# A change to a kernel

A Trainium2 kernel in raw Bass. Each change is traced through the code before it is run; then its result is given, and at the end why.

## The inputs

From the reference program:

~~~python
D_MODEL = 1024
BATCH = 1
SEQ = 256
DEPTH = 1
GRID_W = 64
D_MIX = D_MODEL
HEAD_DIM = 64
N_Q_HEADS = 8
N_KV_HEADS = 2
GQA_GROUP = N_Q_HEADS // N_KV_HEADS
ATTN_W = N_Q_HEADS * HEAD_DIM
KV_W = N_KV_HEADS * HEAD_DIM
LRU_W = D_MIX - ATTN_W
LRU_BLOCKS = 8
LRU_BW = LRU_W // LRU_BLOCKS
LRU_C = 8.0
CONV_W = 4
CONV_PAD_L = 2
ROPE_THETA = 10000.0
ROPE_HALF = HEAD_DIM // 2
Q_BLOCK = 128
N_EXPERTS = 32
TOP_K = 4
D_FF = D_MODEL
SWIGLU_ALPHA = 1.702
SWIGLU_LIMIT = 7.0
MOE_BLOCK = 256
NORM_EPS = 1e-5
IN_W = ATTN_W + 2 * KV_W + 2 * LRU_W
DEPTH_2 = 2
MEM_LEN = 256
N_EVEN = (DEPTH_2 + 1) // 2
N_ODD = DEPTH_2 // 2
EPS = 1e-6
A_HEADS = 4
A_WIDTH = D_MODEL // 2
HEAD_DIM_2 = A_WIDTH // A_HEADS
IDX_HEADS = 16
IDX_DIM = 64
TOPK_MAX = 256
ROPE_THETA_2 = 500000.0
POOL_WINDOWS = (2, 4, 8, 16)
B_WIDTH = D_MODEL - A_WIDTH
POOL_GROUP = B_WIDTH // len(POOL_WINDOWS)
AB_SIZES = (A_WIDTH, A_WIDTH, A_WIDTH, B_WIDTH, IDX_HEADS * IDX_DIM, IDX_HEADS, IDX_DIM)
C_HEADS = 4
def setup_inputs(seed=0):
    out = dict(first_inputs(seed))
    for name, value in second_inputs(seed + 1).items():
        if name != "x":
            out[name + "_2"] = value
    return out
def setup_inputs(seed=0):
    import zlib
    import numpy as np
    out = dict(_drawn_inputs(seed))
    spreads = {}
    factors = {'b_gate': 7.039,
     'b_up': 8.0,
     'b_down': 6.932,
     'norm_cross_2': 8.0,
     'norm_mem_2': 5.876,
     'a_q_norm_2': 8.0,
     'a_k_norm_2': 8.0,
     'conv_b_in_2': 5.544,
     'conv_dw_b_2': 3.117,
     'conv_ln_b_2': 6.406,
     'cross_q_norm_2': 8.0,
     'cross_k_norm_2': 8.0}
    for name, (base, spread) in spreads.items():
        noise = np.random.default_rng([zlib.crc32(name.encode()), seed]).standard_normal(out[name].shape)
        drawn = base * np.exp(spread * noise) if base else spread * noise
        out[name] = __import__('jax').numpy.asarray(drawn.astype(out[name].dtype))
    for name, factor in factors.items():
        out[name] = (out[name] * factor).astype(out[name].dtype)
    return out
~~~

## The kernel

This version passes the check below. Parts that the changes do not touch are left out, as marked.

~~~python
from contextlib import ExitStack
import numpy as np
import concourse.bass as bass
from concourse import mybir
F32 = mybir.dt.float32
I32 = mybir.dt.int32
ALU = mybir.AluOpType
ACT = mybir.ActivationFunctionType
AX = mybir.AxisListType.X
P = 128
T = 256
D = 1024
C = D // P
UNIT = 2048
RING = 12
E = 32
# ... lines 17 to 21 left out
TAPS = 31
ROUNDS = 64 // 8
# ... lines 24 to 33 stand in the diff
for _name, _n in PLAN:
    AT[_name] = N_UNITS
    N_UNITS += _n
HELD = 8
EARLY = AT["w_out"]
# ... lines 39 to 71 left out
SCALED = {0: 0, 2: 1, 3: 2, 4: 3, 5: 4, 6: 5, 7: 6}
# ... lines 73 to 79 left out
class Chain:
    def __init__(self, eng, sem, offset=0):
        self.eng, self.sem, self.offset, self.n = eng, sem, offset, 0
    def mark(self, ins):
        ins.then_inc(self.sem, 1)
        self.n += 1
# ... lines 86 to 90 left out
def build(nc, x, mem, stream, vecs, tables, moe_b, b_down, w_router, b_router, mem_kv, out):
    with ExitStack() as ctx:
# ... lines 93 to 96 left out
        ring = sb("ring", [P, RING, UNIT])
        xT = sb("xT", [P, C, T])
        xn = sb("xn", [P, C, T])
        xg = sb("xg", [P, C, T])
# ... lines 101 to 107 left out
        tsq = sb("tsq", [P, 2, 512])
# ... lines 109 to 125 left out
        ksum = sb("ksum", [P, 16])
        flag = sb("flag", [P, 1], I32)
        load = sb("load", [P, E], I32)
        PS = [ctx.enter_context(nc.psum_tensor(f"bank{i}", [P, 512], F32)) for i in range(8)]
        def V(name, i=0, n=1):
            return vec[:, VAT[name] + i:VAT[name] + i + n]
        def tb(name):
            return tab[:, TAT[name]:TAT[name] + dict(TABLES)[name]]
# ... lines 134 to 141 left out
        def two(bank):
            return PS[bank][:, :].rearrange("p (a t) -> p a t", a=2)
# ... lines 144 to 167 left out
        G = reg(7680, 2, E + 1)
# ... lines 169 to 195 left out
        ckn = [reg(4096, 8, T), reg(8192, 8, T)]
        cvt = [reg(6144, 2, D), reg(10240, 2, D)]
        cqn = [reg(8192, 8, T), reg(0, 8, T)]
        co = [reg(10240, 8, T), reg(2048, 8, T)]
        rmem = reg(12304, T)
# ... lines 201 to 208 stand in the diff
        hp = reg(0, 8, 286)
# ... lines 210 to 216 stand in the diff
        hstd = [std[:, :], prob[:, 0, :, :].rearrange("p b t -> p (b t)"), prob[:, 1, 0, :]]
        landed = [sem(f"landed{s}") for s in range(RING)]
        names = """x_loaded consts_loaded router_loaded mem_loaded bd_loaded pads_ready units_done
            sq_ready stat_mm std_ready xn_ready res_ready dve_chain act_chain
# ... lines 221 to 223 left out
            score_mm nmax_ready exp_done probs_ready pT_mm pT_ready o_mm o_ready
            osq_ready ostat_mm ostd_ready mixed_ready cv_mm
            rout_mm lg_ready gex_ready mask_ready cnt_mm flag_ready tok_mm tok_ready
            gt_mm gt_ready moe_mm xmoe_ready
# ... lines 228 to 234 stand in the diff
        moe_sem_names = """sel_ready selT_mm selT_ready xs_mm xs_ready y_mm y_ready scat_mm chain chain2 passed
            g_mm g_ready u_mm u_ready tg_mm tu_mm sig_in sig_ready h_ready
            g_mm2 g_ready2 u_mm2 u_ready2 tg_mm2 tu_mm2 sig_in2 sig_ready2 h_ready2""".split()
        M = {n: sem(f"moe_{n}") for n in moe_sem_names}
# ... lines 239 to 241 left out
        def _(sp):
            for dst, src in ((vec, vecs), (xT, x)):
                sp.dma_start(dst[:], src).then_inc(S["x_loaded"], 16)
            sp.dma_start(tab[:, TAT["ident"]:TAT["ones"] + P], tables[:, TAT["ident"]:TAT["ones"] + P])\
                .then_inc(S["x_loaded"], 16)
            for u in range(HELD):
                if u == 2:
                    for lo, hi in ((0, TAT["ident"]), (TAT["ones"] + P, NT)):
                        sp.dma_start(tab[:, lo:hi], tables[:, lo:hi]).then_inc(S["consts_loaded"], 16)
                if u == 4:
                    sp.dma_start(ring[:, HELD, :], mem).then_inc(S["mem_loaded"], 16)
                sp.dma_start(ring[:, u, :], stream[u]).then_inc(landed[u], 16)
            for dst, src in ((wr, w_router), (br, b_router), (mbias, moe_b)):
# ... lines 255 to 262 stand in the diff
                sp.dma_start(ring[:, slot_of(u), :], stream[u]).then_inc(landed[slot_of(u)], 16)
            turns = (N_UNITS - EARLY) // RING
            with sp.Fori(1, turns) as i:
                for s in range(RING):
                    sp.wait_ge(S["units_done"], i * RING + (EARLY + s - RING + 1))
                    sp.dma_start(ring[:, s, :], stream[i * RING + (EARLY + s)]).then_inc(landed[s], 16)
            for u in range(EARLY + turns * RING, N_UNITS):
                sp.wait_ge(S["units_done"], u - RING + 1)
                sp.dma_start(ring[:, slot_of(u), :], stream[u]).then_inc(landed[slot_of(u)], 16)
            for j in range(4):
                sp.wait_ge(S["res_ready"], 4 * 6 + j + 1)
                sp.dma_start(out[:, 2 * j:2 * j + 2, :], xT[:, 2 * j:2 * j + 2, :]).then_inc(S["out_stored"], 16)
            sp.wait_ge(S["out_stored"], 64)
        @block.gpsimd
        def _(pool):
            pool.memset(lxp[:, :, 0:2], 0.0).then_inc(S["pads_ready"], 1)
            pool.memset(lxp[:, :, 258:260], 0.0).then_inc(S["pads_ready"], 1)
# ... lines 280 to 291 stand in the diff
            pool.memset(key[:, :, E:E + 1], -1.0)
# ... lines 293 to 296 left out
            pool.memset(up[:, :, 0:16], 0.0).then_inc(S["pads_ready"], 1)
# ... lines 298 to 308 stand in the diff
                return ring[:, slot_of(u), t * P:t * P + n]
            def await_unit(u):
                pe.wait_ge(landed[slot_of(u)], 16 * loads_of(u))
            def stationary(u, dst, rhs, ready=None, after=None):
                await_unit(u)
                for m in range(2):
                    for k in range(C):
                        if ready is not None and m == 0:
                            pe.wait_ge(ready[0], ready[1] + k // ready[2] + 1)
                        mm = pe.matmul(dst[:, m, :], tile(u, m * C + k), rhs[:, k, :], start=(k == 0),
                                       stop=(k == C - 1))
                        if after is not None and (m, k) in after:
                            after[m, k]()
                mm.then_inc(S["units_done"], 1)
# ... lines 323 to 337 left out
            def spread(n):
                pe.wait_ge(S["std_ready"], DEVS[n] + (4 if n == 2 else 2))
                for bank, src in ((4, nst), (7, nst2)) if n == 2 else ((stat_bank(n), nst),):
                    for b in range(2):
                        mm = pe.matmul(PS[bank][:, b * P:(b + 1) * P], src[:, b:b + 1].broadcast_to((P, P)),
                                       tb("ident"), start=True, stop=True)
# ... lines 344 to 352 stand in the diff
                        pe.wait_ge(S["exp_done"], a - 1)
                    score(a, two(2 + a % 2)).then_inc(S["score_mm"], 1)
                def outputs(a):
                    pe.wait_ge(S["probs_ready"], a + 1)
                    if a >= 2:
                        pe.wait_ge(S["pT_ready"], a - 1)
                    bank = two(6 + a % 2)
                    for kb in range(2):
                        for b in range(2):
                            mm = pe.transpose(bank[:, kb, b * P:(b + 1) * P],
                                              prob[:, a % 2, b, kb * P:(kb + 1) * P], tb("ident"))
                    mm.then_inc(S["pT_mm"], 1)
                    if a + 2 < first + count:
                        scores(a + 2)
                    pe.wait_ge(S["pT_ready"], a + 1)
                    if a >= 2:
                        pe.wait_ge(S["o_ready"], a - 1)
                    if fill_sum:
                        fill_sum(a)
                    output(a, two(4 + a % 2)).then_inc(S["o_mm"], 1)
                scores(first)
                scores(first + 1)
                for a in range(first, first + count):
                    if fill:
                        fill(a)
                    outputs(a)
# ... lines 379 to 422 left out
            mm.then_inc(S["units_done"], 1)
            def values(l, i, bank):
                b, hf = i // 2, i % 2
                for k in range(C):
# ... lines 427 to 435 stand in the diff
                    elif k == C - 1:
                        mm.then_inc(S["cv_mm"], 1)
            pe.wait_ge(S["qsq_ready"], 3)
            pe.matmul(PS[4][:, 0:T], tb("heads"), tsq[:, 0, 0:T], start=True, stop=True)\
                .then_inc(S["hstat_mm"], 1)
# ... lines 441 to 477 stand in the diff
                    mm = pe.matmul(bank[:, b, :], qg[:, a % 4, b * P:(b + 1) * P], kz[:, a // 4, :],
                                   start=True, stop=True)
                return mm
            def output1(a, bank):
                for kb in range(2):
# ... lines 483 to 512 stand in the diff
            stat(1)
# ... lines 514 to 757 left out
            pe.wait_ge(S["o_ready"], 12)
            output_linear(AT["ab_out"], mix)
            def cross(l):
                cq, c_o = AT[f"cq{l}"], AT[f"co{l}"]
                for j in range(4):
                    if j >= 2:
                        pe.wait_ge(S["cq_raw"], 4 * l + j - 1)
                    if j == 0:
                        first_unit(cross_norm(l), cq, two(0))
                    else:
                        stationary(cq + j, two(j % 2), xn, normed(cross_norm(l)) if j == 1 else None)
# ... lines 769 to 775 stand in the diff
                    for b in range(2):
                        for c in range(2):
                            mm = pe.matmul(bank[:, b, :], cqn[l][:, 2 * h + c, b * P:(b + 1) * P],
                                           ckn[l][:, 2 * h + c, :], start=(c == 0), stop=(c == 1))
# ... lines 780 to 788 left out
                pe.wait_ge(S["o_ready"], 16 + 4 * l)
# ... lines 790 to 798 left out
            def ffn(l):
                first, n = AT[f"ffn{l}"], cross_norm(l) + 1
# ... lines 801 to 814 left out
            def down(l, g, at):
# ... lines 816 to 826 left out
                mm.then_inc(S["units_done"], 1)
            cross(0)
            ffn(0)
            for j in range(8):
# ... lines 831 to 834 left out
                else:
                    stationary(AT["conv_in"] + j, two(j % 4), xn, normed(5) if j == 1 else None)
            for i, c in enumerate(ON_PE):
                pe.wait_ge(S["hp_ready"], c + 1)
                for t in range(TAPS):
                    pe.wait_ge(S["diag_ready"], i * TAPS + t + 1)
# ... lines 841 to 859 stand in the diff
        @block.scalar
        def _(act):
            chain = Chain(act, S["act_chain"])
            def f(out_, in_, fn, **kw):
                return act.activation(out_, in_, fn, **kw)
            def squares(n, j):
# ... lines 866 to 869 left out
                else:
                    act.wait_ge(S["res_ready"], 4 * RES[n] + j + 1)
                f(sq[:, 2 * j:2 * j + 2, :], xT[:, 2 * j:2 * j + 2, :], ACT.Square).then_inc(S["sq_ready"], 1)
            def deviation(n, eps):
                act.wait_ge(S["stat_mm"], STATS[n] + 1)
                f(nst[:, :], PS[stat_bank(n)][:, 0:2], ACT.Sqrt, scale=1.0 / D, bias=V(eps)).then_inc(S["std_ready"], 1)
# ... lines 876 to 885 left out
            def heads(first, count, scale, src, evacuate, fill=None, fill_sum=None):
                def exps(a):
                    act.wait_ge(S["nmax_ready"], a + 1)
                    if a >= 2:
                        act.wait_ge(S["pT_mm"], a - 1)
                        act.wait_ge(S["probs_ready"], a - 1)
                    for b in range(2):
                        at = 2 * (a % 4) + b
                        e_ = f(prob[:, a % 2, b, :], src(a)[:, b, :], ACT.Exp,
                               scale=rq[:, at:at + 1] if scale is rq else scale,
                               bias=small[:, 2 * (a % 2) + b:2 * (a % 2) + b + 1],
                               accum_out=small[:, 4 + 2 * (a % 2) + b:5 + 2 * (a % 2) + b])
                    e_.then_inc(S["exp_done"], 1)
                exps(first)
                for a in range(first, first + count):
                    if a + 1 < first + count:
                        exps(a + 1)
                    if fill:
                        fill(a)
                    act.wait_ge(S["pT_mm"], a + 1)
                    if a >= 2:
                        act.wait_ge(S["o_mm"], a - 1)
                    f(pT[:, a % 2, :, :], two(6 + a % 2), ACT.Copy).then_inc(S["pT_ready"], 1)
                    act.wait_ge(S["o_mm"], a + 1)
                    if fill_sum:
                        fill_sum(a)
                    evacuate(a, two(4 + a % 2)).then_inc(S["o_ready"], 1)
# ... lines 913 to 926 left out
            for n in range(8):
                d, kind, j = n // 4, (n // 2) % 2, n % 2
# ... lines 929 to 932 left out
                for c in range(2):
                    ch = 2 * j + c
                    last = f((ii if kind else rr)[:, 4 * d + ch, :], two(GATE_BANKS[n])[:, c, :], ACT.Sigmoid,
                             bias=V("lru_b", 8 * kind + 4 * d + ch))
# ... lines 937 to 944 left out
            f(tsq[:, 0, 0:T], PS[5][:, 0:T], ACT.Square).then_inc(S["qsq_ready"], 1)
            f(vt1[:, :, :], PS[5][:, T:2 * T].rearrange("p (a b) -> p a b", a=2), ACT.Copy)
            f(qg[:, 4, :], PS[5][:, 0:T], ACT.Identity, scale=V("gk")).then_inc(S["vk_ready"], 1)
            act.wait_ge(S["rot_mm"], 3)
            f(hstd[2], PS[4][:, 0:T], ACT.Sqrt, scale=1.0 / 64, bias=V("eps6")).then_inc(S["hstd_ready"], 1)
# ... lines 950 to 955 left out
            for n in range(8):
                last = f(rr[:, n, :], rr[:, n, :], ACT.Exp, scale=small[:, 8 + n:9 + n])
            last.then_inc(S["lgsq_ready"], 1)
            def copy_values(l, i, bank):
                if i < 3:
# ... lines 961 to 989 stand in the diff
            f(gtmp[:, :, :], gtmp[:, :, :], ACT.Sigmoid, scale=2.0 * float(np.sqrt(2.0 / np.pi)))\
                .then_inc(S["mult_ready"], 1)
# ... lines 992 to 1006 stand in the diff
            act.wait_ge(S["std_ready"], DEVS[1] + 2)
            for g in range(4):
                act.wait_ge(S["tok_mm"], g + 1)
                f(xtok[:, g // 2, 512 * (g % 2):512 * (g % 2) + 512], PS[6 + g % 2][:, :], ACT.Identity,
                  scale=nst[:, g // 2:g // 2 + 1])\
                    .then_inc(S["tok_ready"], 1)
            act.wait_ge(S["lg_ready"], 2)
            for tk in range(2):
                last = f(exr[:, tk, :], lg[:, tk, 0:E], ACT.Exp, bias=gs[:, tk:tk + 1])
            last.then_inc(S["gex_ready"], 1)
            act.wait_ge(S["gt_mm"], 1)
            f(GT[:, :], PS[4][0:E, 0:T], ACT.Copy).then_inc(S["gt_ready"], 1)
            def copy_xs(n):
                act.wait_ge(M["xs_mm"], n + 1)
                for i in range(2):
                    last = f(xs[:, 4 * i:4 * i + 4, :], PS[4 + i][:, :].rearrange("p (c n) -> p c n", c=4),
# ... lines 1023 to 1113 left out
            def cross(l):
                for j in range(4):
# ... lines 1116 to 1125 left out
                    for c in range(2):
                        last = f(cqn[l][:, 2 * j + c, :], src[:, c, :], ACT.Identity,
                                 scale=V(f"cqg{l}", c))
# ... lines 1129 to 1146 left out
            for j in range(8):
                if j == 0:
                    await_first(5)
                else:
                    act.wait_ge(S["units_done"], AT["conv_in"] + j + 1)
# ... lines 1152 to 1155 left out
            for i, c in enumerate(ON_PE):
                for t in range(TAPS):
# ... lines 1158 to 1160 left out
                    f(diag[:, n % NDIAG, :], tb("ident"), ACT.Copy, scale=V("dw", c * TAPS + t))\
                        .then_inc(S["diag_ready"], 1)
                act.wait_ge(S["dwc_mm"], (i + 1) * TAPS)
# ... lines 1164 to 1176 stand in the diff
            ffn(1)
        @block.vector
        def _(dve):
            chain = Chain(dve, S["dve_chain"])
            link, mark, settle = chain.link, chain.mark, chain.settle
            tt, ts, stt = dve.tensor_tensor, dve.tensor_scalar, dve.scalar_tensor_tensor
            def gains(n, j, gain):
# ... lines 1184 to 1187 left out
                else:
                    dve.wait_ge(S["res_ready"], 4 * RES[n] + j + 1)
                for c in (2 * j, 2 * j + 1):
                    g = gfm[:, c:c + 1] if n == 2 else V(gain, c)
                    ts(xg[:, c, :], xT[:, c, :], g, None, ALU.mult).then_inc(S["xg_ready"], 1)
# ... lines 1193 to 1230 left out
            def heads(first, count, scale, between=None, sparse=False):
                def maxima(a):
                    dve.wait_ge(S["score_mm"], a + 1)
                    bank = two(2 + a % 2)
                    if a - first >= 2:
                        dve.wait_ge(S["exp_done"], a - 1)
                    if a:
                        dve.wait_ge(S["nmax_ready"], a)
                    if sparse:
                        src = tv[:, a % 2, :].rearrange("p (b t) -> p b t", b=2)
                        link(stt(src, bank, scale, pen[:, :, :], ALU.mult, ALU.add))
                        bank = src
                    link(dve.tensor_reduce(mx[:, :], bank, AX, ALU.max))
                    nmax = small[:, 2 * (a % 2):2 * (a % 2) + 2]
                    if scale is rq:
                        at = 2 * (a % 4)
                        stt(nmax, mx[:, :], -1.0, rq[:, at:at + 2], ALU.mult, ALU.mult).then_inc(S["nmax_ready"], 1)
                    else:
                        ts(nmax, mx[:, :], -1.0 if sparse else -scale, None, ALU.mult).then_inc(S["nmax_ready"], 1)
                def divide(a):
                    dve.wait_ge(S["exp_done"], a + 1)
                    if a:
                        dve.wait_ge(S["probs_ready"], a)
                    o = 4 + 2 * (a % 2)
                    link(dve.reciprocal(rs[:, :], small[:, o:o + 2]))
                    tt(prob[:, a % 2, :, :], prob[:, a % 2, :, :], along(rs[:, :], T), ALU.mult)\
                        .then_inc(S["probs_ready"], 1)
                maxima(first)
                for a in range(first, first + count):
                    if a + 1 < first + count:
                        maxima(a + 1)
                    divide(a)
                    if between:
                        between(a)
# ... lines 1265 to 1311 left out
            link(dve.reciprocal(rmem, rmem))
# ... lines 1313 to 1319 stand in the diff
            for j in range(2):
# ... lines 1321 to 1337 left out
            stt(th[:, :, :], sq[:, :, :], 1.0, th[:, :, :], ALU.add, ALU.mult).then_inc(S["m_ready"], 1)
# ... lines 1339 to 1344 left out
            def lru_tail(a):
# ... lines 1346 to 1350 left out
                if a == 4:
                    dve.wait_ge(S["mult_ready"], 2)
                    mark(tt(lg_, lg_, x_, ALU.mult))
# ... lines 1354 to 1366 stand in the diff
                dve.reciprocal(part, part).then_inc(S["krec_ready"], 1)
            def scale_keys(l, i, bank):
                dve.wait_ge(S["kb_mm"], 2 * l + i + 1)
                for h in range(2):
                    c = 4 * i + 2 * h
                    o = tt(kst[l][:, c:c + 2, :], kst[l][:, c:c + 2, :], over(PS[bank][:, h * T:(h + 1) * T], 2),
# ... lines 1373 to 1387 stand in the diff
            dve.wait_ge(S["std_ready"], DEVS[1] + 2)
            dve.wait_ge(S["rout_mm"], 1)
            dve.wait_ge(S["pads_ready"], 6)
            mark(stt(lg[:, 0, 0:E], PS[5][:, 0:E], nst[:, 0:1], br[:, :], ALU.mult, ALU.add))
# ... lines 1392 to 1422 left out
            def select(n, e, b, general, step):
# ... lines 1424 to 1433 left out
                for tk in range(2):
                    last = ts(selg[:, tk, :], sel[:, tk, :], G[:, tk, bass.ds(e, 1)], None, ALU.mult)
                last.then_inc(M["sel_ready"], 1)
            def swiglu(n, e, w, wide, step):
# ... lines 1438 to 1440 left out
                bias = [mb[:, kind, :, w:w + 1] if wide else mb[:, kind, :, :] for kind in range(2)]
# ... lines 1442 to 1533 left out
            def add_index(h):
                dve.wait_ge(S["relu_ready"], h + 1)
                for b in range(2):
                    to, src = sc[:, b, 0:(b + 1) * P], rl[h % 2][:, b, 0:(b + 1) * P]
                    if h == 0:
                        last = ts(to, src, iw[:, b, 0:1], None, ALU.mult)
                    else:
                        if b == 0:
                            dve.wait_ge(S["relu_used"], h)
                        last = stt(to, src, iw[:, b, h:h + 1], to, ALU.mult, ALU.add)
# ... lines 1544 to 1586 left out
            heads(8, 4, float(P) ** -0.5, sparse=True)
            residual(AT["ab_out"], 3, "cross0")
            def cross(l):
                norm(cross_norm(l), f"cross{l}", AT[f"cq{l}"], 0)
                dve.wait_ge(S["cqstd_ready"], l + 1)
                link(dve.reciprocal(rq[:, :], rq[:, :]))
                link(ts(rq[:, :], rq[:, :], 1.0 / 16, None, ALU.mult))
                heads(12 + 4 * l, 4, rq)
                residual(AT[f"co{l}"], cross_norm(l) + 1, f"ffn{l}")
                norm(cross_norm(l) + 1, f"ffn{l}", AT[f"ffn{l}"], 4)
            def ffn(l):
                for g in range(NG):
# ... lines 1599 to 1602 left out
                    dve.wait_ge(S["units_done"], AT[f"ffn{l}"] + ffn_gate_unit(g) + 2)
                    tt(fh[g % 2][:, :, :], ub, fs[g % 2][:, :, :], ALU.mult).then_inc(S["f_h"], 1)
                for j in range(4):
                    if j < 3:
                        dve.wait_ge(S["down_mm"], 3 * l + j + 1)
                    else:
                        dve.wait_ge(S["units_done"], AT[f"ffn{l}"] + 3 * NG)
                    tt(xT[:, 2 * j:2 * j + 2, :], two(j), xT[:, 2 * j:2 * j + 2, :], ALU.add)\
                        .then_inc(S["res_ready"], 1)
# ... lines 1612 to 1618 left out
            def gated(j):
                dve.wait_ge(S["conv_sig"], j + 1)
                stt(hp[:, j, 30:30 + T], two(j % 4)[:, 0, :] if j else un[:, 0, :], V("cin_b", j), csg[:, j % 2, :], ALU.add, ALU.mult)\
                    .then_inc(S["hp_ready"], 1)
            gated(0)
# ... lines 1624 to 1632 stand in the diff
                            mark(ts(hc[:, c, :], hp[:, c, 0:T], w, V("dw_b", c), ALU.mult, ALU.add))
                        else:
                            dve.wait_ge(S["dve_chain"], last[c])
                            o = stt(hc[:, c, :], hp[:, c, t:t + T], w, hc[:, c, :], ALU.mult, ALU.add)
                            if t < TAPS - 1:
                                mark(o)
                            else:
                                o.then_inc(S["hc_dve"], 1)
                        last[c] = chain.n
                        steps += 1
                        if steps % 18 == 0 and gates < C:
                            gated(gates)
# ... lines 1645 to 1652 stand in the diff
                tt(pair, pair, over(rinv[:, 0:T], 2), ALU.subtract).then_inc(S["lnd_ready"], 1)
            dve.wait_ge(S["lnstd_ready"], 1)
            link(dve.reciprocal(rinv[:, 0:T], std[:, 0:T]))
            for c in range(C):
                stt(hc[:, c, :], hc[:, c, :], V("ln_g", c), rinv[:, 0:T], ALU.mult, ALU.mult)\
                    .then_inc(S["lnz_ready"], 1)
            for c in range(C):
# ... lines 1660 to 1665 stand in the diff
def columns(v):
# ... lines 1667 to 1674 left out
def lay_out_stream(a):
# ... lines 1676 to 1684 left out
    for kind, name in enumerate(("lru_wa", "lru_wi")):
# ... lines 1686 to 1693 left out
    moe = s[AT["moe"]:AT["moe"] + 12 * E].reshape(E, 12, P, UNIT)
# ... lines 1695 to 1791 left out
def kernel(**inputs):
# ... lines 1793 to 1807 left out
    nc = _bacc.Bacc("TRN2", target_bir_lowering=False, num_devices=1, dynamic_dma_scratch_size=4096)
# ... lines 1809 to 1815 stand in the diff
    return np.ascontiguousarray(y.transpose(1, 0, 2).reshape(D, T).T)[None]
~~~

## The check

Each version is built for the chip and then run in the instruction-level simulator with its race detector on. The run must end, and the outputs must be finite and agree with the reference within bounds. A version can fail by a data race, a semaphore race, a deadlock, NaN or inf, wrong values, a read of memory that it has not written, or a refusal by the build. The simulator fills memory that was never written with NaN and refuses most reads of bytes that still belong to an earlier tile.

## Change 1, to the kernel above

~~~diff
--- before.py
+++ after.py
@@ -24,10 +24,10 @@
 FAR = -3.0e38
 TAKEN = -3.4e38
 PLAN = [("lru_x", 2), ("q", 2), ("lru_w", 1), ("lru_gate", 2), ("kv", 1), ("cv0", 4), ("ck0", 4),
-        ("ck1", 4), ("cv1", 4), ("w_out", 4), ("moe", 12 * E),
+        ("w_out", 4), ("moe", 12 * E),
         ("iq", 4), ("ikiw", 1), ("dq", 2), ("dk", 2), ("u", 2), ("dv", 2), ("pool", 1), ("ab_out", 4),
         ("cq0", 4), ("co0", 4), ("ffn0", 3 * NG),
-        ("conv_in", 8), ("conv_out", 4),
+        ("conv_in", 8), ("ck1", 4), ("cv1", 4), ("conv_out", 4),
         ("cq1", 4), ("co1", 4), ("ffn1", 3 * NG)]
 AT = {}
 N_UNITS = 0
@@ -201,8 +201,8 @@
         def held(i, a):
             return ring[:, HELD + i, :].rearrange("p (a b) -> p a b", a=a)
         memT = held(0, 8)
-        kst = [held(1, 8), held(0, 8)]
-        vst = held(2, 2)
+        kst = [held(1, 8), ckn[1]]
+        vst = [held(2, 2), cvt[1]]
         memn = held(3, 8)
         fh = [reg(512 * s, 2, T) for s in range(2)]
         fs = [reg(1024 + 512 * s, 2, T) for s in range(2)]
@@ -210,7 +210,7 @@
         hc = reg(2304, 8, T)
         yc = reg(4352, 8, T)
         csg = reg(6400, 2, T)
-        ON_PE = (6, 7)
+        ON_PE = (7,)
         NDIAG = 6
         diag = reg(7000, NDIAG, P)
         GATE_BANKS = (4, 5, 6, 7, 0, 1, 4, 5)
@@ -228,7 +228,7 @@
             iq_ready iqrot_mm iqrot_read iqn_ready iw_ready iscore_mm relu_ready relu_used
             dqk_ready dsq_ready dstat_mm dstd_ready drot_mm dqn_ready dv_ready u_ready pooled_ready pool_mix
             msq_ready mstat_mm mstd_ready memn_ready ck_raw cksq_ready kstd_ready krec_ready kb_mm kn_ready
-            cv_ready k_spilled v_spilled kv_back cq_raw cqsq_ready cqstat_mm cqstd_ready
+            cv_ready k_spilled v_spilled kv_back mem_back ksum_mm cq_raw cqsq_ready cqstat_mm cqstd_ready
             f_sig f_h conv_sig hp_ready diag_ready dwc_mm hc_pe hc_dve lnsum_mm lnd_ready lnsq_ready
             lnstd_ready lnz_ready lnsig_ready yc_ready out_stored""".split()
         S = {n: sem(n) for n in names}
@@ -255,8 +255,8 @@
                 sp.dma_start(dst[:], src).then_inc(S["router_loaded"], 16)
             for u in range(HELD, EARLY + RING):
                 if slot_of(u) == HELD:
-                    sp.wait_ge(S["k_spilled"], 32)
-                    sp.wait_ge(S["v_spilled"], 32)
+                    sp.wait_ge(S["k_spilled"], 16)
+                    sp.wait_ge(S["v_spilled"], 16)
                     sp.wait_ge(S["units_done"], EARLY)
                 elif slot_of(u) < HELD:
                     sp.wait_ge(S["units_done"], u - HELD + 1)
@@ -280,12 +280,10 @@
             pool.memset(kz[:, :, :], 0.0).then_inc(S["pads_ready"], 1)
             pool.wait_ge(S["cv_ready"], 4)
             pool.dma_start(mem_kv[1], ring[:, HELD + 2, :]).then_inc(S["v_spilled"], 16)
+            pool.wait_ge(S["memn_ready"], 16)
+            pool.dma_start(mem_kv[2].rearrange("p (a t) -> p a t", a=8), xg[:, :, :]).then_inc(S["mem_back"], 16)
             pool.wait_ge(S["kn_ready"], 2)
             pool.dma_start(mem_kv[0], ring[:, HELD + 1, :]).then_inc(S["k_spilled"], 16)
-            pool.wait_ge(S["kn_ready"], 4)
-            pool.dma_start(mem_kv[2], ring[:, HELD, :]).then_inc(S["k_spilled"], 16)
-            pool.wait_ge(S["cv_ready"], 8)
-            pool.dma_start(mem_kv[3], ring[:, HELD + 2, :]).then_inc(S["v_spilled"], 16)
             pool.wait_ge(S["res_ready"], 4)
             pool.dma_start(bd[:, :], b_down).then_inc(S["bd_loaded"], 16)
             pool.memset(G[:, :, E:E + 1], 0.0).then_inc(S["pads_ready"], 1)
@@ -298,11 +296,12 @@
             pool.wait_ge(S["o_ready"], 12)
             pool.dma_start(ckn[0][:, :, :], mem_kv[0].rearrange("p (a t) -> p a t", a=8)).then_inc(S["kv_back"], 16)
             pool.dma_start(cvt[0][:, :, :], mem_kv[1].rearrange("p (a t) -> p a t", a=2)).then_inc(S["kv_back"], 16)
-            pool.wait_ge(S["res_ready"], 4 * 3)
-            pool.dma_start(ckn[1][:, :, :], mem_kv[2].rearrange("p (a t) -> p a t", a=8)).then_inc(S["kv_back"], 16)
-            pool.dma_start(cvt[1][:, :, :], mem_kv[3].rearrange("p (a t) -> p a t", a=2)).then_inc(S["kv_back"], 16)
             pool.wait_ge(S["res_ready"], 4 * 4)
             pool.memset(hp[:, :, 0:30], 0.0).then_inc(S["pads_ready"], 1)
+            pool.wait_ge(S["mem_back"], 16)
+            pool.wait_ge(S["xn_ready"], 4 * (SCALED[5] + 1))
+            pool.wait_ge(S["units_done"], AT["conv_in"] + 1)
+            pool.dma_start(xg[:, :, :], mem_kv[2].rearrange("p (a t) -> p a t", a=8)).then_inc(S["mem_back"], 16)
         @block.tensor
         def _(pe):
             def tile(u, t, n=P):
@@ -344,9 +343,11 @@
                 mm.then_inc(S["stat_mm"], 1)
             def first_unit(n, u, dst):
                 stationary(u, dst, xg, gained(n), {(0, 7): lambda: stat(n), (1, 6): lambda: spread(n)})
-            def output_linear(first, rhs, ready=None):
+            def output_linear(first, rhs, ready=None, fill=None):
                 for j in range(4):
                     stationary(first + j, two(j), rhs, ready if j == 0 else None)
+                    if fill and j == 0:
+                        fill()
             def heads(first, count, score, output, fill=None, fill_sum=None):
                 def scores(a):
                     if a - first >= 2:
@@ -427,9 +428,10 @@
                     u = AT[f"cv{l}"] + k // 2
                     if i == 0:
                         await_unit(u)
-                        pe.wait_ge(S["memn_ready"], 8 * l + k + 1)
+                        if l == 0:
+                            pe.wait_ge(S["memn_ready"], k + 1)
                     at = D * (k % 2) + 512 * hf
-                    mm = pe.matmul(PS[bank][:, :], memn[:, k, b * P:(b + 1) * P],
+                    mm = pe.matmul(PS[bank][:, :], (memn, xg)[l][:, k, b * P:(b + 1) * P],
                                    ring[:, slot_of(u), at:at + 512], start=(k == 0), stop=(k == C - 1))
                     if i == 3 and k % 2:
                         mm.then_inc(S["units_done"], 1)
@@ -441,37 +443,40 @@
             pe.wait_ge(S["vk_ready"], 1)
             pe.matmul(PS[4][:, T:2 * T], tb("rot1"), qg[:, 4, :], start=True, stop=True)\
                 .then_inc(S["rot_mm"], 1)
-            for i in range(4):
-                if i < 2:
-                    pe.wait_ge(S["lgate_ready"], i + 1)
+            for i in range(2):
+                pe.wait_ge(S["lgate_ready"], i + 1)
+                values(0, i, i)
+            def memory_fill(a):
+                if a < 2:
+                    pe.wait_ge(S["cv_ready"], a + 1)
+                    values(0, a + 2, a)
+                elif a < 5:
+                    memory_key(a - 2)
+            def memory_key(j):
+                if j == 0:
+                    pe.wait_ge(S["cv_ready"], 3)
                 else:
-                    pe.wait_ge(S["cv_ready"], i - 1)
-                values(0, i, i % 2)
-            def memory_keys(a):
-                l, j = a // 4, a % 4
-                if a == 0:
-                    pe.wait_ge(S["cv_ready"], 4)
-                else:
-                    pe.wait_ge(S["ck_raw"], a)
-                if a in (5, 6):
-                    key_scales(0, a - 5, 1)
-                stationary(AT[f"ck{l}"] + j, two(0), memn, (S["memn_ready"], 8, 1) if a == 4 else None)
+                    pe.wait_ge(S["ck_raw"], j)
+                stationary(AT["ck0"] + j, two(0), memn)
             def key_scales(l, i, bank):
                 pe.wait_ge(S["krec_ready"], l + 1)
-                if i or l:
-                    pe.wait_ge(S["kn_ready"], 2 * l + (i if l == 0 else 0))
                 for h in range(2):
                     for b in range(2):
                         at = 8 * l + 4 * i + 2 * h + b
                         mm = pe.matmul(PS[bank][:, h * T + b * P:h * T + (b + 1) * P],
                                        ksum[:, at:at + 1].broadcast_to((P, P)), tb("ident"), start=True, stop=True)
                 mm.then_inc(S["kb_mm"], 1)
-            def key_sums(a):
-                pe.wait_ge(S["cksq_ready"], a + 1)
+            def key_sums(l, j, bank, col):
+                pe.wait_ge(S["cksq_ready"], 4 * l + j + 1)
                 for b in range(2):
                     for c in range(2):
-                        pe.matmul(PS[4 + a % 2][:, T + b:T + b + 1], tsq[:, a % 2, c * T + b * P:c * T + (b + 1) * P],
-                                  tb("ones")[:, 0:1], start=(c == 0), stop=(c == 1))
+                        mm = pe.matmul(PS[bank][:, col + b:col + b + 1],
+                                       tsq[:, j % 2, c * T + b * P:c * T + (b + 1) * P],
+                                       tb("ones")[:, 0:1], start=(c == 0), stop=(c == 1))
+                mm.then_inc(S["ksum_mm"], 1)
+            def fill_sum(a):
+                if 2 <= a < 5:
+                    key_sums(0, a - 2, 4 + a % 2, T)
             def score1(a, bank):
                 pe.wait_ge(S["qn_ready"], 3)
                 for b in range(2):
@@ -483,30 +488,27 @@
                     mm = pe.matmul(bank[:, 0, :], vt1[:, kb, :], pT[:, a % 2, kb, :], start=(kb == 0),
                                    stop=(kb == 1))
                 return mm
-            heads(0, 8, score1, output1, memory_keys, key_sums)
-            pe.wait_ge(S["ck_raw"], 8)
-            values(1, 0, 0)
+            heads(0, 8, score1, output1, memory_fill, fill_sum)
+            memory_key(3)
+            pe.wait_ge(S["o_ready"], 8)
+            key_sums(0, 3, 4, T)
             for g in range(2):
                 pe.wait_ge(S["osq_ready"], g + 1)
                 for c in range(4):
                     mm = pe.matmul(two(6)[:, g, :], tb("ones"), sq[:, 4 * g + c, :], start=(c == 0),
                                    stop=(c == 3))
                 mm.then_inc(S["ostat_mm"], 1)
-            key_scales(1, 0, 1)
-            key_scales(1, 1, 3)
-            pe.wait_ge(S["o_ready"], 8)
-            for i, bank in ((1, 2), (2, 5), (3, 7)):
-                values(1, i, bank)
-            pe.wait_ge(S["cv_ready"], 6)
-            pe.wait_ge(S["kn_ready"], 4)
             pe.wait_ge(S["mixed_ready"], 8)
-            output_linear(AT["w_out"], xn)
+            def spread_keys():
+                key_scales(0, 0, 5)
+                key_scales(0, 1, 7)
+            output_linear(AT["w_out"], xn, None, spread_keys)
+            pe.wait_ge(S["kn_ready"], 2)
             for tk in range(2):
                 for k in range(C):
                     pe.wait_ge(S["xg_ready"], C + k + 1)
                     if tk == 0 and k == 0:
                         pe.wait_ge(S["router_loaded"], 48)
-                        pe.wait_ge(S["cv_ready"], 8)
                     mm = pe.matmul(PS[5][:, tk * E:(tk + 1) * E], xg[:, k, tk * P:(tk + 1) * P], wr[:, k, :],
                                    start=(k == 0), stop=(k == C - 1))
             mm.then_inc(S["rout_mm"], 1)
@@ -769,7 +771,11 @@
                     if j:
                         head_sum(4 * l + j - 1)
                 head_sum(4 * l + 3)
-                pe.wait_ge(S["kv_back"], 32 * (l + 1))
+                if l == 0:
+                    pe.wait_ge(S["kv_back"], 32)
+                else:
+                    pe.wait_ge(S["kn_ready"], 4)
+                    pe.wait_ge(S["cv_ready"], 8)
                 def score(a, bank):
                     h = (a - 12) % 4
                     pe.wait_ge(S["cq_raw"], 4 * l + 4)
@@ -841,19 +847,36 @@
                     pe.matmul(PS[4 + i][:, 0:T], diag[:, (i * TAPS + t) % NDIAG, :],
                               hp[:, c, t:t + T], start=(t == 0), stop=(t == TAPS - 1))\
                         .then_inc(S["dwc_mm"], 1)
-            for i, c in enumerate((0, 1, 2, 3) + ON_PE + (4, 5)):
+            pe.wait_ge(S["mem_back"], 32)
+            for j in range(4):
+                if j >= 2:
+                    pe.wait_ge(S["ck_raw"], 4 + j - 1)
+                stationary(AT["ck1"] + j, two(2 + j % 2), xg)
+                if j:
+                    key_sums(1, j - 1, 5, 2 * j - 2)
+            key_sums(1, 3, 5, 6)
+            for i, c in enumerate((0, 1, 2, 3) + ON_PE + (4, 5, 6)):
                 if c in ON_PE:
                     pe.wait_ge(S["hc_pe"], ON_PE.index(c) + 1)
                 else:
                     pe.wait_ge(S["hc_dve"], c + 1)
                 mm = pe.matmul(PS[0][:, 0:T], tb("ones"), hc[:, c, :], start=(i == 0), stop=(i == C - 1))
             mm.then_inc(S["lnsum_mm"], 1)
+            values(1, 0, 6)
             for j in range(4):
                 pe.wait_ge(S["lnsq_ready"], j + 1)
                 for c in (2 * j, 2 * j + 1):
                     mm = pe.matmul(PS[1][:, 0:T], tb("ones"), sq[:, c, :], start=(c == 0), stop=(c == C - 1))
             mm.then_inc(S["lnsum_mm"], 1)
-            output_linear(AT["conv_out"], yc, (S["yc_ready"], 0, 1))
+            for i in range(1, 4):
+                if i >= 2:
+                    pe.wait_ge(S["cv_ready"], 4 + i - 1)
+                values(1, i, 6 + i % 2)
+            def spread_keys_again():
+                pe.wait_ge(S["cv_ready"], 8)
+                key_scales(1, 0, 4)
+                key_scales(1, 1, 7)
+            output_linear(AT["conv_out"], yc, (S["yc_ready"], 0, 1), spread_keys_again)
             cross(1)
             ffn(1)
             assert AT["ffn1"] + 3 * NG == N_UNITS
@@ -961,29 +984,32 @@
                     act.wait_ge(S["cv_mm"], 3 * l + i + 1)
                 else:
                     act.wait_ge(S["units_done"], AT[f"cv{l}"] + 4)
-                if l and i == 0:
-                    act.wait_ge(S["v_spilled"], 16)
-                f(vst[:, i // 2, 512 * (i % 2):512 * (i % 2) + 512], PS[bank][:, :], ACT.Copy)\
+                f(vst[l][:, i // 2, 512 * (i % 2):512 * (i % 2) + 512], PS[bank][:, :], ACT.Copy)\
                     .then_inc(S["cv_ready"], 1)
-            def key_chunks(a):
-                l, j = a // 4, a % 4
+            def key_chunk(l, j, bank):
                 act.wait_ge(S["units_done"], AT[f"ck{l}"] + j + 1)
-                if a >= 2:
-                    act.wait_ge(S["o_mm"], a - 1)
-                if a == 4:
-                    act.wait_ge(S["memn_ready"], 16)
-                f(tsq[:, a % 2, :], PS[0][:, :], ACT.Square).then_inc(S["cksq_ready"], 1)
+                if 4 * l + j >= 2:
+                    act.wait_ge(S["ksum_mm"], 4 * l + j - 1)
+                f(tsq[:, j % 2, :], PS[bank][:, :], ACT.Square).then_inc(S["cksq_ready"], 1)
                 for c in range(2):
-                    last = f(kst[l][:, 2 * j + c, :], two(0)[:, c, :], ACT.Identity, scale=V(f"ckg{l}", c))
+                    last = f(kst[l][:, 2 * j + c, :], two(bank)[:, c, :], ACT.Identity, scale=V(f"ckg{l}", c))
                 last.then_inc(S["ck_raw"], 1)
-            def key_deviations(a):
-                chain.mark(f(ksum[:, 2 * a:2 * a + 2], PS[4 + a % 2][:, T:T + 2], ACT.Copy))
-                if a % 4 == 3:
+            def key_deviation(j, bank):
+                act.wait_ge(S["ksum_mm"], j + 1)
+                chain.mark(f(ksum[:, 2 * j:2 * j + 2], PS[bank][:, T:T + 2], ACT.Copy))
+                if j == 3:
                     chain.settle()
-                    part = ksum[:, 2 * a - 6:2 * a + 2]
-                    f(part, part, ACT.Sqrt, scale=1.0 / T, bias=V("eps6")).then_inc(S["kstd_ready"], 1)
-            for i in range(4):
-                copy_values(0, i, i % 2)
+                    f(ksum[:, 0:8], ksum[:, 0:8], ACT.Sqrt, scale=1.0 / T, bias=V("eps6")).then_inc(S["kstd_ready"], 1)
+            def memory_fill(a):
+                if a < 2:
+                    copy_values(0, a + 2, a)
+                elif a < 5:
+                    key_chunk(0, a - 2, 0)
+            def fill_sum(a):
+                if 2 <= a < 5:
+                    key_deviation(a - 2, 4 + a % 2)
+            for i in range(2):
+                copy_values(0, i, i)
             act.wait_ge(S["m_ready"], 1)
             f(th[:, :, :], th[:, :, :], ACT.Sqrt).then_inc(S["mult_ready"], 1)
             act.wait_ge(S["m_ready"], 2)
@@ -992,15 +1018,15 @@
             heads(0, 8, 0.125, lambda a: two(2 + a % 2),
                   lambda a, bank: f(at1[64 * (a // 4):64 * (a // 4) + 64, a % 4, :],
                                     bank[64 * (a // 4):64 * (a // 4) + 64, 0, :], ACT.Copy),
-                  key_chunks, key_deviations)
+                  memory_fill, fill_sum)
+            key_chunk(0, 3, 0)
             act.wait_ge(S["o_ready"], 8)
             f(sq[:, 0:4, :], at1[:, :, :], ACT.Square).then_inc(S["osq_ready"], 1)
             act.wait_ge(S["lru_ready"], 1)
             f(sq[:, 4:8, :], xc[:, :, :], ACT.Square).then_inc(S["osq_ready"], 1)
             act.wait_ge(S["ostat_mm"], 2)
             f(std[:, :], PS[6][:, :], ACT.Sqrt, scale=1.0 / 512, bias=V("eps5")).then_inc(S["ostd_ready"], 1)
-            for i, bank in enumerate((0, 2, 5, 7)):
-                copy_values(1, i, bank)
+            key_deviation(3, 4)
             for j in range(4):
                 squares(1, j)
             deviation(1, "eps5")
@@ -1164,13 +1190,20 @@
                 f(hc[:, c, :], PS[4 + i][:, 0:T], ACT.Identity, bias=V("dw_b", c))\
                     .then_inc(S["hc_pe"], 1)
             for j in range(4):
+                key_chunk(1, j, 2 + j % 2)
+            for j in range(4):
                 act.wait_ge(S["lnd_ready"], j + 1)
                 f(sq[:, 2 * j:2 * j + 2, :], hc[:, 2 * j:2 * j + 2, :], ACT.Square).then_inc(S["lnsq_ready"], 1)
+            copy_values(1, 0, 6)
             act.wait_ge(S["lnsum_mm"], 2)
             f(std[:, 0:T], PS[1][:, 0:T], ACT.Sqrt, scale=1.0 / D, bias=V("eps6")).then_inc(S["lnstd_ready"], 1)
+            act.wait_ge(S["ksum_mm"], 8)
+            f(ksum[:, 8:16], PS[5][:, 0:8], ACT.Sqrt, scale=1.0 / T, bias=V("eps6")).then_inc(S["kstd_ready"], 1)
             for c in range(C):
                 act.wait_ge(S["lnz_ready"], c + 1)
                 f(sq[:, c, :], hc[:, c, :], ACT.Sigmoid, bias=V("ln_b", c)).then_inc(S["lnsig_ready"], 1)
+            for i in range(1, 4):
+                copy_values(1, i, 6 + i % 2)
             norm(6)
             cross(1)
             norm(7)
@@ -1313,7 +1346,7 @@
             dve.wait_ge(S["consts_loaded"], 32)
             def memory(l):
                 for k in range(C):
-                    stt(memn[:, k, :], memT[:, k, :], V(f"mem{l}", k), rmem, ALU.mult, ALU.mult)\
+                    stt((memn, xg)[l][:, k, :], memT[:, k, :], V(f"mem{l}", k), rmem, ALU.mult, ALU.mult)\
                         .then_inc(S["memn_ready"], 1)
             dve.wait_ge(S["mem_loaded"], 16)
             memory(0)
@@ -1354,13 +1387,9 @@
                     settle()
                     link(tt(xc[:, :, :], th[:, 0:4, :], th[:, 4:8, :], ALU.add))
                     tt(xc[:, :, :], xc[:, :, :], lg_, ALU.mult).then_inc(S["lru_ready"], 1)
-                if a == 3:
-                    dve.wait_ge(S["units_done"], AT["ck0"] + 4)
+                if a == 5:
+                    dve.wait_ge(S["units_done"], 2)
                     memory(1)
-                if a == 4:
-                    key_reciprocals(0)
-                if a in (5, 6):
-                    scale_keys(0, a - 5, 1)
             def key_reciprocals(l):
                 dve.wait_ge(S["kstd_ready"], l + 1)
                 part = ksum[:, 8 * l:8 * l + 8]
@@ -1373,15 +1402,16 @@
                            ALU.mult)
                 o.then_inc(S["kn_ready"], 1)
             heads(0, 8, 0.125, between=lru_tail)
-            key_reciprocals(1)
-            scale_keys(1, 0, 1)
-            scale_keys(1, 1, 3)
             dve.wait_ge(S["ostd_ready"], 1)
             link(dve.reciprocal(rinv[:, :], std[:, :]))
             for k in range(C):
                 src, g = (at1, "attn_g") if k < 4 else (xc, "lru_g")
                 stt(xn[:, k, :], src[:, k % 4, :], V(g, k % 4), rinv[:, T * (k // 4):T * (k // 4) + T],
                     ALU.mult, ALU.mult).then_inc(S["mixed_ready"], 1)
+            key_reciprocals(0)
+            scale_keys(0, 0, 5)
+            scale_keys(0, 1, 7)
+            dve.wait_ge(S["mem_back"], 16)
             residual(AT["w_out"], 1, "norm2")
             dve.wait_ge(S["std_ready"], DEVS[1] + 1)
             dve.reciprocal(nst[:, :], nst[:, :]).then_inc(S["std_ready"], 1)
@@ -1624,9 +1654,9 @@
             gated(1)
             steps, gates = 0, 2
             last = {}
-            for first in (0, 2, 4):
+            for group in ((0, 1), (2, 3), (4, 5, 6)):
                 for t in range(TAPS):
-                    for c in (first, first + 1):
+                    for c in group:
                         w = V("dw", c * TAPS + t)
                         if t == 0:
                             dve.wait_ge(S["hp_ready"], c + 1)
@@ -1645,8 +1675,8 @@
                             gates += 1
             assert gates == C
             dve.wait_ge(S["lnsum_mm"], 1)
-            dve.wait_ge(S["hc_dve"], 6)
-            dve.wait_ge(S["hc_pe"], 2)
+            dve.wait_ge(S["hc_dve"], 7)
+            dve.wait_ge(S["hc_pe"], 1)
             link(ts(rinv[:, 0:T], PS[0][:, 0:T], 1.0 / D, None, ALU.mult))
             for j in range(4):
                 pair = hc[:, 2 * j:2 * j + 2, :]
@@ -1660,6 +1690,9 @@
                 dve.wait_ge(S["lnsig_ready"], c + 1)
                 stt(yc[:, c, :], hc[:, c, :], V("ln_b", c), sq[:, c, :], ALU.add, ALU.mult)\
                     .then_inc(S["yc_ready"], 1)
+            key_reciprocals(1)
+            scale_keys(1, 0, 4)
+            scale_keys(1, 1, 7)
             residual(AT["conv_out"], 6, "cross1")
             cross(1)
             ffn(1)
@@ -1809,7 +1842,7 @@
     args = [nc.dram_tensor(f"in_{n}", v.shape, mybir.dt.from_np(v.dtype), kind="ExternalInput").ap()
             for n, v in arrays.items()]
     out = nc.dram_tensor("out_y", (P, C, T), F32, kind="ExternalOutput").ap()
-    mem_kv = nc.dram_tensor("mem_kv", (4, P, UNIT), F32, kind="Internal").ap()
+    mem_kv = nc.dram_tensor("mem_kv", (3, P, UNIT), F32, kind="Internal").ap()
     build(nc, *args, mem_kv, out)
     r = _run(nc, [{f"in_{n}": v for n, v in arrays.items()}], core_ids=[0])
     y = r.results[0]["out_y"]
~~~

### Trace

1. The diff in order:
- PLAN moves ck1 and cv1 behind conv_in. Units before w_out are 2+2+1+2+1+4+4 = 16, so EARLY goes from 24 to 16.
- kst[1] and vst[1] become ckn[1] = reg(8192..10240) and cvt[1] = reg(10240..12288). ON_PE becomes (7,).
- New semaphores are mem_back and ksum_mm. The SP spill waits drop from 32 to 16.
- Pool spills xg to mem_kv[2] and later reloads it. The spills of kst[1] and vst[1] are gone.
- PE: cv0 and ck0 spread through heads, key scales as a fill of w_out in banks 5 and 7. Layer 1 goes into the conv phase on banks 2, 3, 5, 6, 7, 4.
- ACT and DVE follow. memory(1) writes xg at a=5, and DVE takes conv channels in groups of 2, 2, 3.
- mem_kv shrinks to 3.

2. Does the stream still place units? The bodies of slot_of and loads_of are left out. The Fori line puts stream[i*RING + EARLY + s] in slot s, so from EARLY on the slot is (u-16)%12. Units 16..23 go to slots 0..7 after units_done >= u-7, which frees unit u-8, and 16 divides by HELD = 8. Unit 24 is the first in slot 8 and unit 27 the last of that Python loop. Unit 28 in the Fori waits units_done >= 17, the holder of slot 0. MoE starts 4 past EARLY, as before. The counts fit.

3. Is the held area free when unit 24 lands? SP waits k_spilled 16, v_spilled 16 and units_done 16. memn is read only by cv0 and ck0, covered by 16 units. memT is still read by memory(1); Pool waits `memn_ready` 16 before kn_ready and the k spill, so k_spilled implies those reads ended. kst[0] and vst[0] are covered by their own spills.

4. Can that wait stall its own producer? kn_ready 2 needs kb_mm, issued after w_out's first unit. Units 16..19 sit in slots 0..3, loaded before SP meets slot 8. No cycle there.

5. Who owns xg early? memory(1) waits units_done 2; units 0 and 1 both read xg. Pool reads it after memn_ready 16, and DVE waits mem_back 16 before `residual(AT["w_out"], 1, "norm2")`, whose gains write xg next. The body of the first norm is not printed. Also not printed is whether another view covers rmem (12304..12560) between a=3 and a=5.

6. First attention, PE against ACT. values(0,0) and values(0,1) use banks 0 and 1. At a=0 bank 0 waits cv_ready 1; at a=1 bank 1 waits 2. At a=2 memory_key(0) on bank 0 waits cv_ready 3, which is the copy of i=2 from bank 0. At a=3 and 4 it waits ck_raw 1 and 2. ACT issues copy 0 and copy 1 before heads, and its fill(a) stands before its wait on pT_mm a+1, matching PE's fill before outputs. No wait points forward.

7. key_sums at a=2 writes bank 4, columns 256..257, before output(2) in the same bank. PE has waited o_ready 1, so head 0 is out. ACT waits o_mm 3 before key_deviation, so no PE write runs beside its read. It evacuates afterwards, and head 4 waits o_ready 3. A later start clears bits, not data, as the Trainium skill states on its PSUM page, so finished sums stay readable.

8. tsq reuse: chunk j=2 waits ksum_mm 1, j=3 waits 2. In layer 1, j=0 waits 3 and j=1 waits 4. These are exactly the last readers among the key sums. The later cross(1) squares on ACT follow its wait of ksum_mm 8.

9. Tail: memory_key(3) writes bank 0, and ACT squares it before osq. key_sums(0,3) in bank 4 follows o_ready 8. w_out's writes to bank 0 wait mixed_ready 8, which descends from ostd_ready on ACT after key_chunk(0,3). key_scales uses banks 5 and 7, free after o_ready 8 and pT_ready 8. Could PE block in spread_keys? It waits krec_ready, from DVE after kstd_ready, from ACT after ksum_mm 4; all are issued earlier. The removed cv_ready 8 before the router's bank 5 is replaced by kn_ready 2.

10. xg reload: Pool waits mem_back 16, xn_ready 4*(4+1) = 20, and the first conv_in unit. Whether xn_ready rises by four a norm is not printed. PE waits mem_back 32 before ck1. The next gains on xg follow conv_out units, which PE issues after cv1.

11. Conv banks: PE waited hp_ready 8, so gated(6) and gated(7) have read banks 2 and 3. ck1 j=0 and 1 take 2 and 3; j=2 waits ck_raw 5, j=3 waits 6. Sums land in bank 5 columns 0..7, no longer used by a second PE channel. ACT reads them after ksum_mm 8. key_scales column 8+4i+2h+b equals 8+2j+b with j = 2i+h, so the layout agrees.

12. DVE taps: gating at steps 18, 36, 54, 72, 90, 108 gives channels 2..7. Channels 2 and 3 begin at step 63, after gated(2..4). Group (4,5,6) begins at step 125. The final taps give hc_dve 1..7 in channel order, and the sum visits 0,1,2,3,7,4,5,6: eight in all.

13. values(1,0,6) issues after lnsum. i=1 uses bank 7, i=2 waits cv_ready 5, i=3 waits 6. ACT copies i=0 before lnsum_mm 2 and the rest after the sigmoids, which depend on DVE only. Then cv_ready 8 releases bank 4 (hc_pe read earlier on ACT) and bank 7. DVE runs key_reciprocals(1) after yc, so conv_out's first unit and its fill proceed. No cycle.

14. The new kst[1] and vst[1] regions clear hp, hc, yc, csg and diag, which end at 7768. The cross(0) tenants cqn[0] and co[0] are finished by res_ready 12. cross(1) waits kn_ready 4 and cv_ready 8 in place of kv_back.

15. Weighing: no printed line yields a fault. The riskiest new access is the xg reload over norm 5's operand, closed by the xn_ready 20 and units_done waits if the hidden norm increments as the names suggest. Hidden loads_of and the overlap of rmem remain the residue. The forecast is a pass.

Verdict before the run: it passes the check (chance of passing: 77 in 100).

### Result

The version passed the check. It also gave the right result on a Trainium2 chip.

## Why change 1 passed

A near version failed with a data race:

~~~text
PsumBankConflict: PSUM bank conflict (core 0): PE WRITE(bank7) and the earlier Activation READ(bank7) both use PSUM bank 7, partitions 0-31, and nothing orders them: the earlier instruction is Activation instruction #572 and engine PE is only synchronized with Activation instructions through #570.
Prior Instruction I-4942 : ACT Activation wait:S[units_done]>=479 out=[dt.float32@B_set+11776:[[12560, 128], [1, 512]]] in=[dt.float32@bank7_set:[[512, 128], [1, 512]], 0, 1, 0] func=ActivationFunctionType.Copy  update:S[cv_ready]++1
[cut]
~~~

From that version to this one:

~~~diff
--- before.py
+++ after.py
@@ -873,7 +873,9 @@
                     pe.wait_ge(S["cv_ready"], 4 + i - 1)
                 values(1, i, 6 + i % 2)
-            output_linear(AT["conv_out"], yc, (S["yc_ready"], 0, 1))
-            key_scales(1, 0, 4)
-            key_scales(1, 1, 7)
+            def spread_keys_again():
+                pe.wait_ge(S["cv_ready"], 8)
+                key_scales(1, 0, 4)
+                key_scales(1, 1, 7)
+            output_linear(AT["conv_out"], yc, (S["yc_ready"], 0, 1), spread_keys_again)
             cross(1)
             ffn(1)
@@ -1617,7 +1619,4 @@
             def cross(l):
                 norm(cross_norm(l), f"cross{l}", AT[f"cq{l}"], 0)
-                if l:
-                    scale_keys(1, 0, 4)
-                    scale_keys(1, 1, 7)
                 dve.wait_ge(S["cqstd_ready"], l + 1)
                 link(dve.reciprocal(rq[:, :], rq[:, :]))
@@ -1693,4 +1692,6 @@
                     .then_inc(S["yc_ready"], 1)
             key_reciprocals(1)
+            scale_keys(1, 0, 4)
+            scale_keys(1, 1, 7)
             residual(AT["conv_out"], 6, "cross1")
             cross(1)
~~~

The easiest place to break was bank 7 around conv_out. ACT empties it in `copy_values(1, i, 6 + i % 2)` at i=3, then `key_scales(1, 1, 7)` writes it from PE. `pe.wait_ge(S["cv_ready"], 8)` in `spread_keys_again` keeps them apart: layer 1's four copies raise the count from 4 to 8, and i=3 is the last.

The near version lacked that line and called `key_scales` bare after `output_linear`. The message names the ACT Copy, I-4942, that waits `units_done` >=479, the i=3 branch. Its output offset 11776 is 10240+1024+512, the i=3 quarter of `vst[1]`. PE was synchronized only through #570, against #572; that fits the older wait, `cv_ready` 6, before `values(1, 3, 7)`, which covers i=1. The PE write is likely the first matmul of `key_scales(1, 1, 7)`. `krec_ready` does not help: it descends from `kstd_ready`, which ACT raises before these copies.

The message gives the deciding rule: nothing ordered two engines on one bank. The Trainium skill's PSUM page adds that a TensorE write and a ScalarE read on one bank and quadrant at once raise `PSUM_COLLISION`. The near version on a chip: not run. The passing version also gave the right result on a chip.

The trace in hindsight. Step 13 decided it: it closes bank 7 with `cv_ready` 8. Step 15 instead ranked the xg reload as the riskiest access.

One false statement, in step 13: the sigmoids "depend on DVE only". They wait `lnz_ready` from DVE, but DVE first waits `lnstd_ready` from ACT, which waits `lnsum_mm` 2 from PE. The conclusion stands, because PE issues both sums before `values(1, 1, 7)`.

Steps 2, 5 and 10 rested partly on left-out lines: `slot_of`, the first norm, the overlap of rmem, and the `xn_ready` increments. The passing run answers those doubts for this version in the simulator; the chip run showed the right result.

To carry over. When matmuls are moved to a PSUM bank that ACT has just emptied, check that PE waits for the last copy out of that bank, not only for an earlier count of the same semaphore.
